# A change to a kernel

A Trainium2 kernel in raw Bass. Each change is traced through the code before it is run; then its result is given, and at the end why.

## The inputs

From the reference program:

~~~python
D_MODEL = 1024
BATCH = 1
SEQ = 256
DEPTH = 2
HEAD_DIM = 64
NSA_HEADS = 8
NSA_GROUPS = 2
CMP_BLOCK = 32
CMP_STRIDE = 16
CMP_HIDDEN = 256
SEL_BLOCK = 64
SEL_TOPK = 8
NSA_WINDOW = 512
SWA_HEADS = 8
SWA_GROUPS = 2
SWA_WINDOW = 128
FOX_HEADS = 8
FOX_GATE_BIAS = 3.0
Q_BLOCK = 128
REL_BUCKETS = 32
REL_MAX_DIST = 128
D_FF = 2816
N_BRANCH = 3
LN_EPS = 1e-5
DN_ALPHA = (2 * DEPTH) ** 0.25
DN_BETA = (8 * DEPTH) ** -0.25
W_A = NSA_HEADS * HEAD_DIM
KV_A = NSA_GROUPS * HEAD_DIM
W_B = SWA_HEADS * HEAD_DIM
KV_B = SWA_GROUPS * HEAD_DIM
W_C = FOX_HEADS * HEAD_DIM
D_IN = W_A + 6 * KV_A + 3 * NSA_HEADS + W_B + 2 * KV_B + 3 * W_C + FOX_HEADS
N_MIXERS = 2
SSD_D_INNER = 2 * D_MODEL
SSD_HEAD_DIM = 64
SSD_N_HEADS = SSD_D_INNER // SSD_HEAD_DIM
SSD_N_GROUPS = 4
SSD_HEADS_PER_GROUP = SSD_N_HEADS // SSD_N_GROUPS
SSD_D_STATE = 128
SSD_D_CONV = 4
SSD_CHUNK = 128
SSD_CONV_DIM = SSD_D_INNER + 2 * SSD_N_GROUPS * SSD_D_STATE
ATT_HEAD_DIM = 64
ROPE_THETA = 500000.0
def setup_inputs(seed=0):
    out = dict(first_inputs(seed))
    for name, value in second_inputs(seed + 1).items():
        if name != "x":
            out[name + "_2"] = value
    return out
def setup_inputs(seed=0):
    import zlib
    import numpy as np
    out = dict(_drawn_inputs(seed))
    spreads = {}
    factors = {'cmp_pe_k': 28.302,
     'cmp_pe_v': 5.167,
     'swa_sinks': 7.675,
     'fox_b_f': 39.64,
     'b_gate': 51.826,
     'ssd_conv_b_2': 3.151,
     'ssd_d_2': 30.103,
     'ssd_norm_w_2': 5.033,
     'moe_b_router_group_2': 18.366,
     'moe_b_router_expert_2': 6.492}
    for name, (base, spread) in spreads.items():
        noise = np.random.default_rng([zlib.crc32(name.encode()), seed]).standard_normal(out[name].shape)
        drawn = base * np.exp(spread * noise) if base else spread * noise
        out[name] = jnp.asarray(drawn.astype(out[name].dtype))
    for name, factor in factors.items():
        out[name] = (out[name] * factor).astype(out[name].dtype)
    return out
~~~

## The kernel

This version passes the check below. Parts that the changes do not touch are left out, as marked.

~~~python
from contextlib import ExitStack
import numpy as np
import concourse.bass as bass
from concourse import mybir
F32 = mybir.dt.float32
F32R = mybir.dt.float32r
I32 = mybir.dt.int32
ALU = mybir.AluOpType
ACT = mybir.ActivationFunctionType
AX = mybir.AxisListType.X
P = 128
D = 1024
# ... lines 13 to 16 left out
HD = 64
SCALE = HD ** -0.5
NEG = -1e30
D_FF = 2816
CHUNK = 256
# ... lines 22 to 25 left out
NC_CMP = 15
# ... lines 27 to 37 left out
    def __init__(self, sem, credit=0):
        self.sem = sem
        self.base = credit
        self.issued = credit
    def one(self):
        self.issued += 1
        return 1
    def at(self, n):
        return self.base + n
class Chain:
    def __init__(self, sem):
        self.sem = sem
        self.n = 0
    def link(self, eng, ins):
        self.n += 1
        ins.then_inc(self.sem, 1)
        eng.wait_ge(self.sem, self.n)
class WeightStream:
# ... lines 56 to 63 left out
    def slot(self, pos):
        return self.ring[:, pos % RING, :]
# ... lines 66 to 84 left out
    def ready(self, pe, pos):
        pe.wait_ge(self.landed[pos % RING], self.value[pos])
def cols8(ap):
    return ap.rearrange("p (k n) -> p k n", k=8)
# ... lines 89 to 132 left out
        self.ident = sb("ident", [P, P])
# ... lines 134 to 136 left out
        self.tiny = sb("tiny", [P, 64])
        self.taken = 0
        self.etaken = 0
        self.ps = ctx.enter_context(nc.psum_tensor("ps", [P, 8, 512], F32))
# ... lines 141 to 147 left out
        self.small = self.counted("small_loads_landed")
# ... lines 149 to 182 left out
        self.aux_pe = self.counted("aux_tensor_steps")
        self.aux_act = self.counted("aux_scalar_steps")
        self.aux_dve = self.counted("aux_vector_steps")
# ... lines 186 to 208 left out
    def take(self, n):
        v = self.arena[:, self.taken:self.taken + n]
        self.taken += n
        assert self.taken <= 14600, self.taken
        return v
# ... lines 214 to 218 left out
def window(view, offset, dims):
    return bass.AP(view.tensor, view.offset + offset, [view.ap[0]] + dims)
def setup_stage(c):
    nc, a, ps = c.nc, c.a, c.ps
# ... lines 223 to 229 left out
    with nc.Block() as block:
        @block.sync
        def _(sp):
            sp.dma_start(c.x[:, :, :], a["x"][0].rearrange("(t p) n -> p t n", p=P)).then_inc(c.small.sem, 16)
            sp.dma_start(c.ident[:, :], a["c_ident"]).then_inc(c.small.sem, 16)
            sp.dma_start(rb[0:32, :], a["rel_bias"]).then_inc(c.small.sem, 16)
            sp.dma_start(onehot[0:32, :], a["c_onehot"]).then_inc(c.small.sem, 16)
            sp.dma_start(bmask[0:16, :], a["c_bmask"]).then_inc(c.small.sem, 16)
            sp.dma_start(E_v[:, 16, :], a["c_causal"]).then_inc(c.small.sem, 16)
            sp.dma_start(c.tri[:, :, :], a["c_tri"]).then_inc(c.small.sem, 16)
            sp.dma_start(c.tiny[:, 0:2], a["c_cols"]).then_inc(c.small.sem, 16)
# ... lines 241 to 246 left out
        def _(pe):
            pe.wait_ge(c.small.sem, 16 * 8)
# ... lines 249 to 255 left out
        def _(dve):
            dve.memset(c.ones[:, :], 1.0)
            dve.memset(c.zeros[:, :], 0.0)
            dve.memset(c.tiny[:, 2:3], 0.0).then_inc(s.used, RING)
            dve.memset(c.tiny[:, 3:4], 0.0).then_inc(c.h_full.sem, 4)
            dve.memset(c.tiny[:, 8:9], 0.0).then_inc(c.units_done.sem, UNITS)
            dve.memset(c.tiny[:, 4:8], 0.0).then_inc(c.setup_dve.sem, 1)
# ... lines 263 to 297 left out
def flip_bias_stage(c):
# ... lines 299 to 302 left out
    with c.nc.Block() as block:
        @block.sync
        def _(sp):
            sp.dma_start(flip, c.a["c_flip"]).then_inc(c.small.sem, 16)
        @block.tensor
        def _(pe):
            pe.wait_ge(c.bias_landed.sem, 16)
            pe.wait_ge(c.small.sem, c.small.at(16))
            for h in range(N_TILES):
# ... lines 312 to 314 left out
                pe.matmul(c.ps[:, h % 8, 0:384], flip, E_v[:, h, :], start=True, stop=True).then_inc(c.aux_pe.sem, c.aux_pe.one())
        @block.vector
        def _(dve):
            for h in range(0, N_TILES, 2):
                dve.wait_ge(c.aux_pe.sem, c.aux_pe.at(h + 1))
                dve.tensor_copy(E_v[:, h, :], c.ps[:, h % 8, 0:384]).then_inc(c.aux_dve.sem, c.aux_dve.one())
        @block.scalar
        def _(act):
            for h in range(1, N_TILES, 2):
                act.wait_ge(c.aux_pe.sem, c.aux_pe.at(h + 1))
                act.activation(E_v[:, h, :], c.ps[:, h % 8, 0:384], ACT.Copy).then_inc(c.aux_act.sem, c.aux_act.one())
# ... lines 326 to 340 left out
def mlp_programs(c, mlp, load_norm, load_first, w_parts, x_parts, h_parts, hid, sg):
    nc, ps, s = c.nc, c.ps, c.stream
# ... lines 343 to 361 left out
    with nc.Block() as block:
# ... lines 363 to 368 left out
        def _(pe):
# ... lines 370 to 373 left out
            def chunk(i, n):
                for u, (slot, half, b) in enumerate(units(n)):
                    pe.wait_ge(c.w_split.sem, i * 6 * BODY + c.w_split.at(6 * n + u + 1))
                    w = [part(b, which, slot) for which in range(2)]
                    if u < 4:
# ... lines 379 to 381 left out
                        for k in range(KT):
                            for of_w, of_x in PARTS:
                                mm = pe.matmul(ps[:, 4 + m % 4, u % 2 * S:(u % 2 + 1) * S], w[of_w][:, k, :],
                                               x_parts[of_x][:, k, :], start=(k == 0 and (of_w, of_x) == PARTS[0]),
                                               stop=(k == KT - 1 and (of_w, of_x) == PARTS[-1]))
                    else:
                        pe.wait_ge(c.h_full.sem, i * TURN + c.h_full.at(2 * n + half + 1))
                        for t in range(TT):
                            for cols in range(2):
                                for of_w, of_h in PARTS:
                                    mm = pe.matmul(ps[:, 2 * t + cols, :], h_parts[of_h][:, half, t * P:(t + 1) * P],
                                                   w[of_w][:, cols * 512:(cols + 1) * 512], start=False, stop=False)
                    mm.then_inc(c.units_done.sem, 1)
# ... lines 395 to 399 left out
        def _(act):
            load_norm(act)
            def chunk(i, n):
                for u, (slot, half, b) in enumerate(units(n)):
# ... lines 404 to 406 left out
                    act.activation(part(b, 0, slot), source(slot, half), ACT.Copy).then_inc(c.w_hi.sem, 1)
# ... lines 408 to 412 left out
            for part_k in range(4):
                k = slice(2 * part_k, 2 * part_k + 2)
                act.activation(x_parts[0][:, k, :], c.xT[:, k, :], ACT.Copy).then_inc(c.x_hi.sem, 1)
# ... lines 416 to 453 left out
def norm_stage(c, weight, last=False):
    nc, ps, s = c.nc, c.ps, c.stream
# ... lines 456 to 459 left out
    with nc.Block() as block:
# ... lines 461 to 468 left out
        def _(dve):
            ch = c.dve_chain
            for t in range(TT):
# ... lines 472 to 474 left out
                for half in range(2):
                    ins = dve.bn_stats(stats[:, t, half, :], c.x[:, t, half * 512:(half + 1) * 512])
# ... lines 477 to 479 left out
            for t in range(TT):
                dve.wait_ge(c.std.sem, c.std.at(t + 1))
                ch.link(dve, dve.reciprocal(rstd[:, t, 0:1], rstd[:, t, 1:2]))
                ch.link(dve, dve.tensor_scalar(c.x[:, t, :], c.x[:, t, :], mv[:, t, 0:1], rstd[:, t, 0:1], ALU.subtract, ALU.mult))
                if t == 0:
                    dve.wait_ge(c.norm_loaded.sem, c.norm_loaded.at(0))
                ch.link(dve, dve.tensor_tensor(c.x[:, t, :], c.x[:, t, :], c.norm[:, 0, :], ALU.mult))
                dve.tensor_tensor(c.x[:, t, :], c.x[:, t, :], c.norm[:, 1, :], ALU.add).then_inc(c.x_new.sem, c.x_new.one())
        @block.scalar
        def _(act):
# ... lines 490 to 492 left out
            if not last:
                for t in range(TT):
                    act.wait_ge(c.xT_ps.sem, c.xT_ps.at(t + 1))
                    act.activation(c.xT[:, :, t * P:(t + 1) * P],
                                   ps[:, 4 + 2 * t:6 + 2 * t, :].rearrange("p b (k n) -> p (b k) n", k=4), ACT.Copy)
        @block.tensor
        def _(pe):
            if not last:
                for t in range(TT):
                    pe.wait_ge(c.x_new.sem, c.x_new.at(t + 1))
                    for k in range(KT):
                        m = pe.transpose(ps[:, 4 + 2 * t + k // 4, (k % 4) * P:(k % 4 + 1) * P],
                                         c.x[:, t, k * P:(k + 1) * P], c.ident[:, :])
# ... lines 506 to 510 left out
    def __init__(self, products, copy, engine, needs=(), frees=0):
        self.products = products
        self.copy = copy
        self.engine = engine
        self.needs = needs
        self.frees = frees
def run_projections(c, groups, pe=None, act=None, dve=None, banks=(4, 5, 6, 7), owed=0):
# ... lines 518 to 522 left out
    for g, grp in enumerate(groups):
        bank = c.ps[:, banks[g % nb], :]
        if pe is not None:
# ... lines 526 to 528 left out
            for pos in grp.needs:
                s.ready(pe, pos)
# ... lines 531 to 550 left out
def copier(dst, src):
    def copy(eng, bank):
        if eng.engine == mybir.EngineType.Activation:
            return eng.activation(dst, src(bank), ACT.Copy)
        return eng.tensor_copy(dst, src(bank))
    return copy
def feature_tiles(c, pos, cols, dst, engine, frees=0):
# ... lines 558 to 560 left out
class Unit:
    def __init__(self, q, k, nk, bias, values, extra=None, sink=None):
# ... lines 563 to 565 left out
        self.bias = bias
# ... lines 567 to 569 left out
def attention_stage(c, units, raw, nm, lsum, before=None):
    nc, ps, s = c.nc, c.ps, c.stream
# ... lines 572 to 578 left out
    def blocks(u):
        if units[u].nk == NC_CMP:
            return [(0, 0, 0), (1, 0, P)]
        return [(0, 0, 0), (0, P, P), (1, 0, 2 * P)]
    with nc.Block() as block:
        @block.tensor
        def _(pe):
            for step in range(n + 3):
# ... lines 587 to 599 left out
                if 0 <= u < n:
# ... lines 601 to 605 left out
                    for slot, k0, col in blocks(u):
                        m = pe.transpose(ps[0:nk, 2 + u % 2, col:col + P], p[:, slot, k0:k0 + nk], c.ident[:, :])
# ... lines 608 to 622 left out
        def _(dve):
            ch = c.dve_chain
            for step in range(n + 4):
                u = step
                if u < n:
# ... lines 628 to 632 left out
                    ins = dve.scalar_tensor_tensor(sv, lay(u, ps[:, u % 2, :]), SCALE, un.bias, ALU.mult, ALU.add)
                    ins.then_inc(c.s_ready.sem, c.s_ready.one())
                    dve.wait_ge(c.s_ready.sem, c.s_ready.at(u + 1))
                    ch.link(dve, dve.tensor_reduce(mx[u % 2], sv, AX, ALU.max))
                    if un.sink is not None:
                        ins = dve.tensor_scalar(nm[:, u, :], mx[u % 2], -1.0, un.sink, ALU.mult, ALU.min)
                    else:
                        ins = dve.tensor_scalar(nm[:, u, :], mx[u % 2], -1.0, None, ALU.mult)
                    ins.then_inc(c.nm_ready.sem, c.nm_ready.one())
                u = step - 4
                if 0 <= u < n:
                    dve.wait_ge(c.o_ps.sem, c.o_ps.at(u + 1))
                    dve.tensor_copy(raw[:, u, :, :], ps[:, 4 + u % 2, 0:2 * HD].rearrange("p (s d) -> p s d", s=2)
                                    ).then_inc(c.o_raw.sem, c.o_raw.one())
        @block.scalar
        def _(act):
            for step in range(n + 2):
                u = step
                if u < n:
                    act.wait_ge(c.nm_ready.sem, c.nm_ready.at(u + 1))
                    sv = lay(u, sb_s[u % 3])
                    for slot in range(2):
                        ins = act.activation(sv[:, slot, :], sv[:, slot, :], ACT.Exp, bias=nm[:, u, slot:slot + 1],
                                             accum_out=lsum[:, u, slot:slot + 1])
                    ins.then_inc(c.p_ready.sem, c.p_ready.one())
                u = step - 2
                if 0 <= u < n:
# ... lines 660 to 664 left out
                    act.activation(sb_pT[u % 2][0:nk, 0:w], ps[0:nk, 2 + u % 2, 0:w], ACT.Copy
                                   ).then_inc(c.pt_ready.sem, c.pt_ready.one())
    c.next_stage()
def transpose_mix(c, rows, outT, n):
    def tensor(pe):
        for g in range(n // 2):
            if g >= 4:
                pe.wait_ge(c.mixT.sem, c.mixT.at(g - 3))
            for f in range(2 * g, 2 * g + 2):
                for t in range(TT):
                    m = pe.transpose(c.ps[:, 4 + g % 4, (f % 2) * S + t * P:(f % 2) * S + (t + 1) * P],
                                     rows[:, 1 - t, f * P:(f + 1) * P], c.ident[:, :])
            m.then_inc(c.mixT_ps.sem, c.mixT_ps.one())
    def scalar(act):
        for g in range(n // 2):
            act.wait_ge(c.mixT_ps.sem, c.mixT_ps.at(g + 1))
            act.activation(outT[:, 2 * g:2 * g + 2, :], c.ps[:, 4 + g % 4, :].rearrange("p (f n) -> p f n", f=2),
                           ACT.Copy).then_inc(c.mixT.sem, c.mixT.one())
    return tensor, scalar
class MixPlan:
    def __init__(self, c, l):
        s, a = c.stream, c.a
        w = a["w_in"][l]
        def pair(c0, i):
            def part(g, h):
                lo, src = (2 * h + g) * HD, c0 + 256 * g + (2 * i + h) * HD
                return (lambda v: cols8(v)[:, :, lo:lo + HD]), w[:, src:src + HD].rearrange("(k p) n -> p k n", p=P)
# ... lines 692 to 700 left out
        self.qc = [straight(2072 + CHUNK * i) for i in range(2)]
        self.kc = [straight(2584 + CHUNK * i) for i in range(2)]
        self.vc = [straight(3096 + CHUNK * i) for i in range(2)]
        self.gf = s.add(((lambda v: cols8(v)[:, :, 0:24]), w[:, 1280:1304].rearrange("(k p) n -> p k n", p=P)),
                        ((lambda v: cols8(v)[:, :, 24:32]), w[:, 3608:3616].rearrange("(k p) n -> p k n", p=P)))
        self.cw1 = [[s.add(col_piece(a[name][l][r * D:(r + 1) * D, :], 0)) for r in range(2)]
                    for name in ("cmp_k_w1", "cmp_v_w1")]
        self.cw2 = s.add(((lambda v: v[:, 0:P].rearrange("p (j n) -> p j n", j=2)), a["cmp_k_w2"][l].rearrange("(j p) n -> p j n", p=P)),
                         ((lambda v: v[:, P:2 * P].rearrange("p (j n) -> p j n", j=2)), a["cmp_v_w2"][l].rearrange("(j p) n -> p j n", p=P)))
        self.proj_end = len(s.loads)
        self.br = []
        self.gate = []
        for b, name in enumerate(("w_br_a", "w_br_b", "w_br_c")):
            self.br.append([s.add(row_piece(a[name][l], r * 2 * P)) for r in range(2)])
            self.gate.append([s.add(col_piece(a["w_gate"][l], b * D + CHUNK * i)) for i in range(4)])
        self.out = [s.add(row_piece(a["w_out"][l], r * 2 * P)) for r in range(4)]
        self.end = len(s.loads)
def mix_buffers(c):
    c.taken = 0
    b = {}
    b["qT"] = c.take(12 * S).rearrange("p (i n) -> p i n", i=12)
    b["kT"] = c.take(7 * S).rearrange("p (i n) -> p i n", i=7)
    b["v"] = c.take(3 * 2 * P).rearrange("p (v t n) -> p v t n", v=3, t=2)
    b["vc"] = c.take(2 * 512).rearrange("p (t n) -> p t n", t=2)
# ... lines 725 to 731 stand in the diff
    b["bf"] = c.take(8)
    b["sinks"] = c.take(8)
    b["bgate"] = c.take(24)
    b["lf"] = c.take(16).rearrange("p (t n) -> p t n", t=2)
    b["lt"] = c.take(32).rearrange("p (k t n) -> p k t n", k=2, t=2)
    b["cT"] = c.take(2 * S).rearrange("p (k n) -> p k n", k=2)
    b["G"] = c.take(48).rearrange("p (s n) -> p s n", s=2)
    b["nm"] = c.take(2 * N_UNITS).rearrange("p (u s) -> p u s", s=2)
    b["lsum"] = c.take(2 * N_UNITS).rearrange("p (u s) -> p u s", s=2)
    b["es"] = c.take(16).rearrange("p (u s) -> p u s", s=2)
    b["raw"] = c.take(N_UNITS * 2 * HD).rearrange("p (u s d) -> p u s d", u=N_UNITS, s=2)
    return b
def mix_projection_stage(c, plan, b, l):
    nc, s, a = c.nc, c.stream, c.a
    def pair_tiles(pos, i0, last):
        def cols(k, j):
            return cols8(s.slot(pos))[:, k, j * P:(j + 1) * P]
        return feature_tiles(c, pos, cols, b["qT"][:, i0:i0 + 2, :], "act", 1)
    def straight_tiles(pos, dst):
        return feature_tiles(c, pos, lambda k, j: cols8(s.slot(pos))[:, k, j * P:(j + 1) * P], dst, "act", 1)
    def kv_tile(pos, ik, iv):
        w = cols8(s.slot(pos))
# ... lines 754 to 759 left out
    def compress_input():
        w = cols8(s.slot(plan.cmp))
        return Group(lambda bank: [[(bank[64 * par:64 * par + 64, q * P:(q + 1) * P], w[:, k, q * HD:(q + 1) * HD],
                                     c.xT[:, k, par:S:2]) for k in range(KT)] for q in range(4) for par in range(2)],
                     copier(b["z2"], lambda bank: bank), "dve", (plan.cmp,), 1)
    def value_rows(pos, i):
        w = cols8(s.slot(pos))
        return Group(lambda bank: [[(bank[:, t * S:(t + 1) * S], c.xT[:, k, t * P:(t + 1) * P], w[:, k, :])
                                    for k in range(KT)] for t in range(TT)],
                     copier(b["vc"][:, :, i * CHUNK:(i + 1) * CHUNK], lambda bank: bank.rearrange("p (t n) -> p t n", t=2)),
                     "dve", (pos,), 1)
    wgf = cols8(s.slot(plan.gf))
# ... lines 772 to 775 left out
              + kv_tile(plan.slc, 0, 0) + kv_tile(plan.win, 1, 1)
              + [pair_tiles(plan.qb[i], 4 + 2 * i, False) for i in range(2)] + kv_tile(plan.kvb, 2, 2)
              + [straight_tiles(plan.qc[i], b["qT"][:, 8 + 2 * i:10 + 2 * i, :]) for i in range(2)]
              + [straight_tiles(plan.kc[i], b["kT"][:, 3 + 2 * i:5 + 2 * i, :]) for i in range(2)]
              + [value_rows(plan.vc[i], i) for i in range(2)] + [gf])
    with nc.Block() as block:
        @block.sync
        def _(sp):
            s.issue(sp, plan.cw1[0][0] + AHEAD)
        @block.tensor
        def _(pe):
            _, owed = run_projections(c, groups, pe=pe)
            settle(c, pe, owed)
        @block.scalar
        def _(act):
            for dst, src in ((b["pe"], a["c_pe"][l]), (b["bf"], a["fox_b_f"][l].partition_broadcast(P)),
                             (b["sinks"], a["swa_sinks"][l].partition_broadcast(P)), (b["bgate"], a["c_bgate"][l])):
                act.dma_start(dst, src).then_inc(c.small.sem, 16)
            run_projections(c, groups, act=act)
        @block.vector
        def _(dve):
            run_projections(c, groups, dve=dve)
    c.small.issued += 64
# ... lines 799 to 830 stand in the diff
            pe.wait_ge(c.aux_act.sem, c.aux_act.at(3))
            for g in range(2):
                for j in range(2):
                    pe.matmul(ps[64 * g:64 * g + 64, 7, 0:NC_CMP], w2[:, 0, j, :], hidT[:, 0, j, g * NC_CMP:(g + 1) * NC_CMP],
                              start=(j == 0), stop=(j == 1))
            for g in range(2):
                for j in range(2):
                    pe.matmul(ps[0:NC_CMP, 7, 64 + g * HD:64 + (g + 1) * HD], hidT[:, 1, j, g * NC_CMP:(g + 1) * NC_CMP],
                              w2[:, 1, j, :], start=(j == 0), stop=(j == 1))
            pe.drain().then_inc(c.aux_pe.sem, c.aux_pe.one())
            pe.drain().then_inc(s.used, 1)
# ... lines 842 to 875 stand in the diff
            dve.tensor_copy(b["kcT"], ps[:, 7, 0:NC_CMP])
            dve.tensor_copy(b["vcmp"][0:NC_CMP, :, :], ps[0:NC_CMP, 7, 64:64 + 2 * HD].rearrange("p (g n) -> p g n", g=2))
    c.next_stage()
def mix_units(c, b):
    def bias(h):
        return window(c.E[:, :], h * 384, [[P, 2], [1, S]])
    units = []
    for branch in range(3):
        for h in range(8):
            g, i = h // 4, h % 4
            lo = 64 * g
            q = (lambda t, i=i, lo=lo: b["qT"][lo:lo + 64, i, t * P:(t + 1) * P])
            if branch < 2:
                units.append(Unit(q, b["kT"][lo:lo + 64, branch, :], S, bias(h),
                                  [b["v"][:, branch, t, g * HD:(g + 1) * HD] for t in range(TT)]))
            else:
                units.append(Unit(q, b["kcT"][lo:lo + 64, :], NC_CMP, window(c.E[:, :], h * 384 + 31, [[P, 2], [16, NC_CMP]]),
                                  [b["vcmp"][0:NC_CMP, g, :]]))
    for h in range(8):
        g, i = h // 4, h % 4
        lo = 64 * g
        q = (lambda t, i=i, lo=lo: b["qT"][lo:lo + 64, 4 + i, t * P:(t + 1) * P])
        units.append(Unit(q, b["kT"][lo:lo + 64, 2, :], S, bias(8 + h),
                          [b["v"][:, 2, t, g * HD:(g + 1) * HD] for t in range(TT)], sink=b["sinks"][:, h:h + 1]))
    for h in range(8):
        i, lo = h // 2, 64 * (h % 2)
        q = (lambda t, i=i, lo=lo: b["qT"][lo:lo + 64, 8 + i, t * P:(t + 1) * P])
        extra = (lambda t, h=h: [(b["cT"][0:8, 0, t * P:(t + 1) * P], c.ident[0:8, h:h + 1].to_broadcast([8, S])),
                                 (c.ident[0:8, h:h + 1].to_broadcast([8, P]), b["cT"][0:8, 1, :])])
        units.append(Unit(q, b["kT"][lo:lo + 64, 3 + i, :], S, bias(16),
# ... lines 906 to 909 left out
def mix_combine_stage(c, b):
    nc = c.nc
    raw, nm, lsum, es, G = b["raw"], b["nm"], b["lsum"], b["es"], b["G"]
    rows = c.arena[:, 0:2 * 1536].rearrange("p (s n) -> p s n", s=2)
    outT_v = raw[:, 0:24, :, :].rearrange("p u s d -> p (u s d)").rearrange("p (f n) -> p f n", f=12)
    tensor, scalar = transpose_mix(c, rows, outT_v, 12)
    with nc.Block() as block:
        @block.vector
        def _(dve):
            ch = c.dve_chain
            dve.tensor_tensor(es, nm[:, 24:32, :], spread(b["sinks"], 2), ALU.subtract).then_inc(c.aux_dve.sem, c.aux_dve.one())
            dve.wait_ge(c.aux_act.sem, c.aux_act.at(1))
            ch.link(dve, dve.tensor_tensor(lsum[:, 24:32, :], lsum[:, 24:32, :], es, ALU.add))
            ch.link(dve, dve.tensor_scalar(lsum, lsum, 1e-30, None, ALU.max))
            ch.link(dve, dve.reciprocal(lsum, lsum))
            ch.link(dve, dve.tensor_scalar(lsum[:, 16:24, 1], lsum[:, 16:24, 1], c.tiny[:, 0:1], None, ALU.mult))
            for br, col in ((0, 1), (1, 2), (2, 0)):
                gv = bass.AP(G.tensor, G.offset + col, [G.ap[0], [3, 8], [24, 2]])
                ins = dve.tensor_tensor(lsum[:, 8 * br:8 * br + 8, :], lsum[:, 8 * br:8 * br + 8, :], gv, ALU.mult)
            ch.link(dve, ins)
            def head_rows(m):
                return rows[:, :, m * 512:(m + 1) * 512].rearrange("p s (h d) -> p h s d", h=8)
            def scaled(dst, u0):
                return dve.tensor_tensor(dst, raw[:, u0:u0 + 8, :, :], spread(lsum[:, u0:u0 + 8, :], HD), ALU.mult)
# ... lines 934 to 936 left out
            scaled(raw[:, 8:16, :, :], 8)
            ch.link(dve, scaled(raw[:, 16:24, :, :], 16))
            ch.link(dve, dve.tensor_tensor(raw[:, 8:16, :, :], raw[:, 8:16, :, :], raw[:, 16:24, :, :], ALU.add))
            dve.tensor_tensor(head_rows(0), head_rows(0), raw[:, 8:16, :, :], ALU.add).then_inc(c.mix.sem, c.mix.one())
        @block.scalar
        def _(act):
            act.wait_ge(c.aux_dve.sem, c.aux_dve.at(1))
            act.activation(es, es, ACT.Exp).then_inc(c.aux_act.sem, c.aux_act.one())
# ... lines 945 to 951 left out
def mix_merge_stage(c, plan, b, outT, load_norm):
    nc, s, ps = c.nc, c.stream, c.ps
# ... lines 954 to 956 left out
    with nc.Block() as block:
# ... lines 958 to 961 left out
        def _(pe):
            for g in range(24):
# ... lines 964 to 967 left out
                if f == 0:
                    for pos in plan.br[br]:
                        s.ready(pe, pos)
                if f % 2 == 0:
                    s.ready(pe, plan.gate[br][f // 2])
                w = cols8(s.slot(plan.gate[br][f // 2]))
# ... lines 974 to 984 left out
            for r in range(4):
                s.ready(pe, plan.out[r])
# ... lines 987 to 997 left out
        def _(act):
            load_norm(act)
            for g in range(24):
# ... lines 1001 to 1003 left out
                act.activation(sgm[g % 2], ps[:, 4 + g % 4, 0:S], ACT.Sigmoid, bias=b["bgate"][:, g:g + 1]
                               ).then_inc(c.gate_act.sem, c.gate_act.one())
        @block.vector
        def _(dve):
            ch = c.dve_chain
            for g in range(24):
# ... lines 1010 to 1014 left out
                else:
                    tmp = tmps[g % 2]
                    dve.wait_ge(c.merged.sem, c.merged.at(g - 1))
                    ch.link(dve, dve.tensor_tensor(tmp, out, sgm[g % 2], ALU.mult))
                    dve.tensor_tensor(mT[:, f, :], mT[:, f, :], tmp, ALU.add).then_inc(c.merged.sem, c.merged.one())
    c.next_stage()
def token_mix(c, plan, l, load_norm):
# ... lines 1022 to 1024 left out
    attention_stage(c, mix_units(c, b), b["raw"], b["nm"], b["lsum"])
    outT = mix_combine_stage(c, b)
    mix_merge_stage(c, plan, b, outT, load_norm)
class SsdPlan:
    def __init__(self, c):
        s, a = c.stream, c.a
        w = a["ssd_w_in_2"][0]
        self.z = [s.add(col_piece(w, CHUNK * i)) for i in range(8)]
        self.xbc = [s.add(col_piece(w, 2048 + CHUNK * i)) for i in range(12)]
# ... lines 1034 to 1037 left out
def ssd_mixer(c, plan, load_norm):
    nc, s, ps, a = c.nc, c.stream, c.ps, c.a
# ... lines 1040 to 1062 left out
    def z_group(i):
        w = cols8(s.slot(plan.z[i]))
# ... lines 1065 to 1068 left out
    with nc.Block() as block:
        @block.sync
        def _(sp):
            for dst, src in ((cols[:, 0:152], a["c_ssd"]), (dtb, a["ssd_dt_bias_2"][0].partition_broadcast(P)),
                             (alog, a["ssd_a_log_2"][0].partition_broadcast(P))):
                sp.dma_start(dst, src).then_inc(c.small.sem, 16)
            s.issue(sp, plan.proj_end + AHEAD)
        @block.tensor
        def _(pe):
            owed = 0
            for g in range(8 + 24):
# ... lines 1080 to 1086 left out
                if is_z:
                    s.ready(pe, plan.z[g])
                    w = cols8(s.slot(plan.z[g]))
                    tiles = [(ps[:, bank, j * S:(j + 1) * S], j) for j in range(2)]
                    free = 1
                else:
                    i = g - 8
                    if i % 2 == 0:
                        s.ready(pe, plan.xbc[i // 2])
                    w = cols8(s.slot(plan.xbc[i // 2]))
# ... lines 1097 to 1107 left out
            s.ready(pe, plan.dt)
            w = cols8(s.slot(plan.dt))
# ... lines 1110 to 1119 left out
        def _(act):
# ... lines 1121 to 1124 left out
            for i in range(24):
                act.wait_ge(c.by_dve.sem, c.by_dve.at(i + 1))
                act.activation(xbc[:, i, :], conv[i % 2], ACT.Silu).then_inc(c.aux_act.sem, c.aux_act.one())
        @block.vector
        def _(dve):
            ch = c.dve_chain
            dve.wait_ge(c.small.sem, c.small.at(48))
            for i in range(24):
                dve.wait_ge(c.proj_full.sem, c.proj_full.at(8 + i + 1))
                if i >= 2:
                    dve.wait_ge(c.aux_act.sem, c.aux_act.at(i - 1))
                u, y = ps[:, 4 + i % 4, 0:S], conv[i % 2]
                ch.link(dve, dve.tensor_scalar(y, u, conv_w[:, i, 3:4], conv_b[:, i:i + 1], ALU.mult, ALU.add))
                for k in (2, 1, 0):
                    d = 3 - k
                    ins = dve.scalar_tensor_tensor(y[:, d:S], u[:, 0:S - d], conv_w[:, i, k:k + 1], y[:, d:S], ALU.mult, ALU.add)
                    if k:
                        ch.link(dve, ins)
                ins.then_inc(c.by_dve.sem, c.by_dve.one())
# ... lines 1144 to 1148 left out
    with nc.Block() as block:
        @block.scalar
        def _(act):
            ch = c.act_chain
            act.wait_ge(c.aux_dve.sem, c.aux_dve.at(1))
            ch.link(act, act.activation(dt1, dt1, ACT.Exp, scale=-1.0))
            act.activation(alog, alog, ACT.Exp).then_inc(c.aux_act.sem, c.aux_act.one())
            act.activation(dt1, dt1, ACT.Ln, bias=c.ones[:, 0:1]).then_inc(c.aux_act.sem, c.aux_act.one())
        @block.vector
        def _(dve):
            ch = c.dve_chain
            dve.scalar_tensor_tensor(dt1, dt, -1.0, dt, ALU.mult, ALU.max).then_inc(c.aux_dve.sem, c.aux_dve.one())
            dve.wait_ge(c.aux_act.sem, c.aux_act.at(2))
            ch.link(dve, dve.scalar_tensor_tensor(dt, dt, 0.0, dt1, ALU.max, ALU.add))
            dve.scalar_tensor_tensor(da, dt, -1.0, bass.AP(alog.tensor, alog.offset, [alog.ap[0], [0, 2], [1, 32]]),
                                     ALU.mult, ALU.mult).then_inc(c.aux_dve.sem, c.aux_dve.one())
# ... lines 1165 to 1170 left out
            for g in range(PG):
                dve.wait_ge(c.aux_pe.sem, c.aux_pe.at(g + 1))
                dve.tensor_tensor(cb[:, g, 0:S], ps[:, 4 + g % 4, 0:S], c.tri[:, 0, :], ALU.mult)
                dve.tensor_tensor(cb[:, g, S:384], ps[:, 4 + g % 4, S:384], c.tri[:, 1, P:S], ALU.mult).then_inc(c.by_dve.sem, c.by_dve.one())
            dve.wait_ge(c.aux_pe.sem, c.aux_pe.at(5))
# ... lines 1176 to 1179 left out
        def _(pe):
# ... lines 1181 to 1187 left out
            for g in range(PG):
                pe.matmul(ps[:, 4 + g, 0:S], xbc[:, 16 + g, 0:P], xbc[:, 20 + g, :], start=True, stop=True)
                pe.matmul(ps[:, 4 + g, S:384], xbc[:, 16 + g, P:S], xbc[:, 20 + g, P:S], start=True, stop=True
                          ).then_inc(c.aux_pe.sem, c.aux_pe.one())
            pe.wait_ge(c.aux_dve.sem, c.aux_dve.at(2))
# ... lines 1193 to 1198 left out
            m.then_inc(c.aux_pe.sem, c.aux_pe.one())
    c.next_stage()
    with nc.Block() as block:
# ... lines 1202 to 1220 left out
        def _(dve):
            ch = c.dve_chain
            for step in range(NH + 3):
# ... lines 1224 to 1236 left out
                if h >= 0 and h % 2 == 1:
                    i = h // 2
                    dve.wait_ge(c.o_ps.sem, c.o_ps.at(h + 1))
                    ins = dve.scalar_tensor_tensor(xbc[:, i, :], xbc[:, i, :], dskip[:, i:i + 1], ps[:, 2 + i % 2, 0:S], ALU.mult, ALU.add)
                    ins.then_inc(c.o_raw.sem, c.o_raw.one())
# ... lines 1242 to 1251 left out
    with nc.Block() as block:
# ... lines 1253 to 1256 left out
        def _(act):
            load_norm(act)
            for i in range(16):
                act.activation(xbc[:, i, :], zT[:, i, :], ACT.Square).then_inc(c.aux_act.sem, c.aux_act.one())
# ... lines 1261 to 1264 left out
        def _(pe):
            for g in range(PG):
                for i in range(4):
                    pe.wait_ge(c.aux_act.sem, c.aux_act.at(4 * g + i + 1))
                    m = pe.matmul(ps[:, 4 + g, 0:S], c.ones[:, :], xbc[:, 4 * g + i, :], start=(i == 0), stop=(i == 3))
                m.then_inc(c.aux_pe.sem, c.aux_pe.one())
# ... lines 1271 to 1282 left out
        def _(dve):
            ch = c.dve_chain
            for g in range(PG):
                dve.wait_ge(c.aux_pe.sem, c.aux_pe.at(g + 1))
# ... lines 1287 to 1291 left out
                for i in range(4):
                    k = 4 * g + i
                    ins = dve.scalar_tensor_tensor(zT[:, k, :], zT[:, k, :], norm_w[:, k:k + 1], rstd, ALU.mult, ALU.mult)
                ins.then_inc(c.mix.sem, c.mix.one())
# ... lines 1296 to 1310 left out
def router_stage(c, plan, l):
    nc, s, ps, a = c.nc, c.stream, c.ps, c.a
# ... lines 1313 to 1320 left out
    bias = c.take(36)
# ... lines 1322 to 1331 left out
    with nc.Block() as block:
        @block.sync
        def _(sp):
            sp.dma_start(bias[:, 0:4], a["moe_b_router_group_2"][l].partition_broadcast(P)).then_inc(c.small.sem, 16)
            sp.dma_start(bias[:, 4:36], a["moe_b_router_expert_2"][l].partition_broadcast(P)).then_inc(c.small.sem, 16)
            sp.dma_start(first, a["c_first"]).then_inc(c.small.sem, 16)
            sp.dma_start(iota, a["c_iota"]).then_inc(c.small.sem, 16)
            s.issue(sp, plan.router_end + AHEAD)
            sp.wait_ge(c.aux_dve.sem, c.aux_dve.at(7))
# ... lines 1341 to 1344 left out
        def _(pe):
# ... lines 1346 to 1351 left out
            m.then_inc(c.aux_pe.sem, c.aux_pe.one())
            settle(c, pe, 1)
            pe.wait_ge(c.aux_dve.sem, c.aux_dve.at(2))
# ... lines 1355 to 1358 left out
            m.then_inc(c.aux_pe.sem, c.aux_pe.one())
            pe.wait_ge(c.aux_dve.sem, c.aux_dve.at(5))
# ... lines 1361 to 1363 left out
            pe.transpose(ps[0:1, 7, 0:P], most[:, 0:1], c.ident[:, :]).then_inc(c.aux_pe.sem, c.aux_pe.one())
        @block.scalar
        def _(act):
            act.wait_ge(c.aux_dve.sem, c.aux_dve.at(1))
            act.activation(eg, eg, ACT.Exp).then_inc(c.aux_act.sem, c.aux_act.one())
            act.wait_ge(c.aux_dve.sem, c.aux_dve.at(3))
            act.activation(sc[:, 5, :], sc[:, 5, :], ACT.Exp).then_inc(c.aux_act.sem, c.aux_act.one())
        @block.vector
        def _(dve):
# ... lines 1373 to 1381 left out
            dve.wait_ge(c.small.sem, c.small.at(64))
            dve.wait_ge(c.aux_pe.sem, c.aux_pe.at(1))
# ... lines 1384 to 1387 left out
            dve.tensor_tensor(eg, lg[:, :, 0:4], over(sc[:, 0, :], 1, 4), ALU.subtract).then_inc(c.aux_dve.sem, c.aux_dve.one())
            do(dve.tensor_scalar(og, og, 1.0, -NEG, ALU.subtract, ALU.mult))
            for t in range(TT):
                ins = dve.tensor_tensor(e32[:, t, :].rearrange("p (g n) -> p g n", g=4), lg[:, t, 4:36].rearrange("p (g n) -> p g n", g=4),
                                        spread(o1[:, t, 0:4], 8), ALU.add)
            do(ins)
            dve.wait_ge(c.aux_act.sem, c.aux_act.at(1))
# ... lines 1395 to 1399 left out
            dve.tensor_tensor(mask, o1, o2, ALU.add).then_inc(c.aux_dve.sem, c.aux_dve.one())
            dve.tensor_tensor(sc[:, 5, :], sc[:, 0, :], sc[:, 3, :], ALU.subtract).then_inc(c.aux_dve.sem, c.aux_dve.one())
            dve.wait_ge(c.aux_act.sem, c.aux_act.at(2))
# ... lines 1403 to 1406 left out
            dve.tensor_tensor(w32, o1, over(sc[:, 6, :], 1, 32), ALU.mult).then_inc(c.aux_dve.sem, c.aux_dve.one())
            dve.wait_ge(c.aux_pe.sem, c.aux_pe.at(2))
# ... lines 1409 to 1412 left out
            dve.tensor_reduce(most[:, 0:1], slots[:, :, 0:32], mybir.AxisListType.XY, ALU.max).then_inc(c.aux_dve.sem, c.aux_dve.one())
            dve.wait_ge(c.aux_pe.sem, c.aux_pe.at(3))
            do(dve.tensor_copy(gT[0:32, :], ps[0:32, 5, 0:S]))
            do(dve.tensor_reduce(most[0:1, 2:3], ps[0:1, 7, 0:P], AX, ALU.max))
            dve.tensor_copy(sT[0:32, :], ps[0:32, 5, S:2 * S]).then_inc(c.aux_dve.sem, c.aux_dve.one())
            dve.tensor_scalar(c.over[0:1, 0:1], most[0:1, 2:3], float(SLOTS), None, ALU.is_ge).then_inc(c.aux_dve.sem, c.aux_dve.one())
# ... lines 1419 to 1423 left out
def experts_stage(c, mlp, l, load_norm, slots, iota):
    nc, ps, s = c.nc, c.ps, c.stream
# ... lines 1426 to 1462 left out
    with nc.Block() as block:
# ... lines 1464 to 1569 left out
        def _(act):
# ... lines 1571 to 1574 left out
            def packed():
# ... lines 1576 to 1580 left out
                def tokens_out(count):
                    act.wait_ge(K.gathered, count)
                    act.activation(xe, ps[:, 4:6, :].rearrange("p b (k n) -> p (b k) n", k=4), ACT.Copy).then_inc(K.xe_full, 1)
                tokens_out(1)
                with act.Fori(0, TURNS) as i:
# ... lines 1586 to 1589 left out
                    act.activation(hT, ps[:, 6, :].rearrange("p (j n) -> p j n", j=4), ACT.Copy).then_inc(K.hT_full, 1)
                    tokens_out(i + 2)
                    act.wait_ge(s.used, i * RING + (p0 + RING))
                    act.activation(y[:, 512:D], ps[:, 6, :], ACT.Copy).then_inc(K.y_full[1], 1)
# ... lines 1594 to 1651 left out
def dilated_mixer(c, plan, load_norm):
    nc, s, ps, a = c.nc, c.stream, c.ps, c.a
# ... lines 1654 to 1656 left out
    raw = c.take(24 * 2 * HD).rearrange("p (u s d) -> p u s d", u=24, s=2)
# ... lines 1658 to 1690 left out
    with nc.Block() as block:
        @block.sync
        def _(sp):
            for dst, src in ((masks, a["c_dilated"]), (rotm, a["c_rot"]), (pos_i, a["positions_2"][0].partition_broadcast(P))):
                sp.dma_start(dst, src).then_inc(c.small.sem, 16)
# ... lines 1696 to 1701 left out
        def _(act):
            run_projections(c, groups, act=act)
            act.wait_ge(c.aux_dve.sem, c.aux_dve.at(2))
# ... lines 1705 to 1707 left out
        def _(dve):
            ch = c.dve_chain
            dve.wait_ge(c.small.sem, c.small.at(48))
            ch.link(dve, dve.tensor_copy(ang, pos_i))
            ch.link(dve, dve.tensor_scalar(ang, ang, c.tiny[:, 1:2], None, ALU.mult))
            for out, shift in ((sinT, 0.0), (cosT, 0.25)):
# ... lines 1714 to 1720 left out
                dve.tensor_scalar(out, red, -3.1415925, None, ALU.max).then_inc(c.aux_dve.sem, c.aux_dve.one())
    c.small.issued += 48
    c.next_stage()
    with nc.Block() as block:
        @block.tensor
        def _(pe):
            for i in range(24):
                if i >= 4:
                    pe.wait_ge(c.by_dve.sem, c.by_dve.at(i - 3))
                pe.matmul(ps[:, 4 + i % 4, 0:S], rotm, qk[:, i, :], start=True, stop=True).then_inc(c.aux_pe.sem, c.aux_pe.one())
        @block.vector
        def _(dve):
            ch = c.dve_chain
            for i in range(24):
                dve.wait_ge(c.aux_pe.sem, c.aux_pe.at(i + 1))
                ins = dve.tensor_tensor(rot[:, (i % 2) * S:(i % 2 + 1) * S], ps[:, 4 + i % 4, 0:S], sinT, ALU.mult)
                ins.then_inc(c.by_dve.sem, c.by_dve.one())
# ... lines 1738 to 1758 left out
    with nc.Block() as block:
# ... lines 1760 to 1763 left out
        def _(dve):
# ... lines 1765 to 1769 left out
            for g in range(3):
                ins = dve.tensor_tensor(w[:, g, :], top, nmv[:, g, :], ALU.subtract)
            ins.then_inc(c.aux_dve.sem, c.aux_dve.one())
            dve.wait_ge(c.aux_act.sem, c.aux_act.at(1))
# ... lines 1774 to 1777 left out
            for g in range(3):
                ins = dve.tensor_tensor(w[:, g, :], w[:, g, :], den, ALU.mult)
            do(ins)
            hr = rows.rearrange("p s (h d) -> p h s d", h=8)
            for g in range(3):
                rg = raw[:, 8 * g:8 * g + 8, :, :]
                ins = dve.tensor_tensor(hr if g == 0 else rg, rg, spread(w[:, g, :].rearrange("p (u s) -> p u s", s=2), HD), ALU.mult)
            do(ins)
            do(dve.tensor_tensor(raw[:, 8:16, :, :], raw[:, 8:16, :, :], raw[:, 16:24, :, :], ALU.add))
            dve.tensor_tensor(hr, hr, raw[:, 8:16, :, :], ALU.add).then_inc(c.mix.sem, c.mix.one())
        @block.scalar
        def _(act):
            load_norm(act)
            act.wait_ge(c.aux_dve.sem, c.aux_dve.at(1))
            act.activation(w, w, ACT.Exp).then_inc(c.aux_act.sem, c.aux_act.one())
# ... lines 1793 to 1924 left out
~~~

## The check

Each version is built for the chip and then run in the instruction-level simulator with its race detector on. The run must end, and the outputs must be finite and agree with the reference within bounds. A version can fail by a data race, a semaphore race, a deadlock, NaN or inf, wrong values, a read of memory that it has not written, or a refusal by the build. The simulator fills memory that was never written with NaN and refuses most reads of bytes that still belong to an earlier tile.

## Change 1, to the kernel above

~~~diff
--- before.py
+++ after.py
@@ -725,7 +725,7 @@
     b["z2"] = c.take(4 * P)
     b["gf"] = c.take(2 * 32).rearrange("p (t n) -> p t n", t=2)
     b["hidT"] = c.take(2 * 2 * 30).rearrange("p (v j n) -> p v j n", v=2, j=2)
-    b["hb"] = c.take(4)
+    b["hrow"] = c.take(CHUNK)
     b["kcT"] = c.take(15)
     b["vcmp"] = c.take(2 * HD).rearrange("p (g n) -> p g n", g=2)
     b["pe"] = c.take(32)
@@ -799,32 +799,33 @@
     c.next_stage()
 def mix_small_stage(c, plan, b):
     nc, s, ps = c.nc, c.stream, c.ps
-    z2, hidT = b["z2"], b["hidT"]
+    z2, hidT, hrow = b["z2"], b["hidT"], b["hrow"]
+    zc = window(b["raw"], 0, [[16 * 2 * NC_CMP, 2], [2 * NC_CMP, 16], [1, 2 * NC_CMP]])
     with nc.Block() as block:
         @block.sync
         def _(sp):
             s.issue(sp, plan.proj_end + AHEAD)
         @block.tensor
         def _(pe):
-            pe.wait_ge(c.small.sem, c.small.at(0))
-            for v in range(2):
-                for r in range(2):
-                    s.ready(pe, plan.cw1[v][r])
-                for j in range(2):
-                    def w1(m):
-                        return cols8(s.slot(plan.cw1[v][m // 8]))[:, m % 8, j * P:(j + 1) * P]
-                    for m in range(16):
-                        pe.matmul(ps[:, 4 + v, j * 32:j * 32 + 30], w1(m), window(z2, v * 2 * P + m, [[P, 2], [8, NC_CMP]]),
-                                  start=(m == 0), stop=(m == 15))
-                    for m in range(16):
-                        mm = pe.matmul(ps[:, 4 + v, j * 32 + 30:j * 32 + 31], w1(m), b["pe"][:, v * 16 + m:v * 16 + m + 1],
-                                       start=(m == 0), stop=(m == 15))
-                mm.then_inc(c.aux_pe.sem, c.aux_pe.one())
+            pe.wait_ge(c.aux_dve.sem, c.aux_dve.at(1))
+            for m in range(16):
+                for v in range(2):
+                    if m % 8 == 0:
+                        s.ready(pe, plan.cw1[v][m // 8])
+                    mm = pe.matmul(ps[64 * v:64 * v + 2 * NC_CMP, 4 + v, 0:CHUNK], zc[:, v, m, :], cols8(s.slot(plan.cw1[v][m // 8]))[:, m % 8, :],
+                                   start=(m == 0), stop=(m == 15))
+            mm.then_inc(c.aux_pe.sem, c.aux_pe.one())
             pe.wait_ge(c.aux_dve.sem, c.aux_dve.at(3))
             for t in range(TT):
                 mm = pe.matmul(ps[0:8, 6, 0:S], b["lf"][:, t, :], c.tri[:, t, :], start=(t == 0), stop=(t == 1))
                 if t == 0:
                     mm.then_inc(s.used, 4)
+            mm.then_inc(c.aux_pe.sem, c.aux_pe.one())
+            pe.wait_ge(c.aux_act.sem, c.aux_act.at(2))
+            for v in range(2):
+                r = slice(64 * v, 64 * v + 2 * NC_CMP)
+                for j in range(2):
+                    mm = pe.transpose(ps[:, 4 + v, j * 32:j * 32 + 2 * NC_CMP], hrow[r, j * P:(j + 1) * P], c.ident[r, r])
             mm.then_inc(c.aux_pe.sem, c.aux_pe.one())
             s.ready(pe, plan.cw2)
             w2 = s.slot(plan.cw2).rearrange("p (v j n) -> p v j n", v=16, j=2)
@@ -842,34 +843,37 @@
         @block.scalar
         def _(act):
             ch = c.act_chain
-            act.wait_ge(c.aux_dve.sem, c.aux_dve.at(1))
+            act.wait_ge(c.aux_dve.sem, c.aux_dve.at(2))
             ch.link(act, act.activation(b["lt"][:, 1, :, :], b["lt"][:, 1, :, :], ACT.Exp, scale=-1.0))
             act.activation(b["lt"][:, 1, :, :], b["lt"][:, 1, :, :], ACT.Ln, bias=c.ones[:, 0:1]).then_inc(c.aux_act.sem, c.aux_act.one())
+            act.wait_ge(c.aux_pe.sem, c.aux_pe.at(1))
             for v in range(2):
-                act.wait_ge(c.aux_pe.sem, c.aux_pe.at(v + 1))
-                for j in range(2):
-                    ins = act.activation(b["hb"][:, 2 * v + j:2 * v + j + 1], ps[:, 4 + v, j * 32 + 30:j * 32 + 31], ACT.Copy)
-                ch.link(act, ins)
-                for j in range(2):
-                    ins = act.activation(hidT[:, v, j, :], ps[:, 4 + v, j * 32:j * 32 + 30], ACT.Gelu_apprx_tanh,
-                                         bias=b["hb"][:, 2 * v + j:2 * v + j + 1])
-                ins.then_inc(c.aux_act.sem, c.aux_act.one())
+                r = slice(64 * v, 64 * v + 2 * NC_CMP)
+                ins = act.activation(hrow[r, :], ps[r, 4 + v, 0:CHUNK], ACT.Gelu_apprx_tanh)
+            ins.then_inc(c.aux_act.sem, c.aux_act.one())
+            act.wait_ge(c.aux_pe.sem, c.aux_pe.at(3))
+            act.activation(hidT, ps[:, 4:6, 0:64].rearrange("p v (j n) -> p v j n", j=2)[:, :, :, 0:2 * NC_CMP],
+                           ACT.Copy).then_inc(c.aux_act.sem, c.aux_act.one())
             for t in range(TT):
                 act.activation(b["G"][:, 1 - t, :], b["gf"][:, t, 0:24], ACT.Sigmoid)
         @block.vector
         def _(dve):
             ch = c.dve_chain
             dve.wait_ge(c.small.sem, c.small.at(0))
+            for v in range(2):
+                ins = dve.tensor_tensor(window(b["raw"], v * 16 * 2 * NC_CMP, [[2 * NC_CMP, 16], [NC_CMP, 2], [1, NC_CMP]]),
+                                        window(z2, v * 2 * P, [[1, 16], [P, 2], [8, NC_CMP]]),
+                                        window(b["pe"], v * 16, [[1, 16], [0, 2], [0, NC_CMP]]), ALU.add)
+            ins.then_inc(c.aux_dve.sem, c.aux_dve.one())
             for t in range(TT):
                 ins = dve.tensor_tensor(b["lt"][:, 0, t, :], b["gf"][:, t, 24:32], b["bf"], ALU.add)
             ch.link(dve, ins)
             dve.scalar_tensor_tensor(b["lt"][:, 1, :, :], b["lt"][:, 0, :, :], -1.0, b["lt"][:, 0, :, :], ALU.mult, ALU.max).then_inc(c.aux_dve.sem, c.aux_dve.one())
             ch.link(dve, dve.tensor_scalar(b["sinks"], b["sinks"], -1.0, None, ALU.mult))
-            dve.memset(c.tiny[:, 8:9], 0.0).then_inc(c.aux_dve.sem, c.aux_dve.one())
             dve.wait_ge(c.aux_act.sem, c.aux_act.at(1))
             dve.scalar_tensor_tensor(b["lf"], b["lt"][:, 0, :, :], 0.0, b["lt"][:, 1, :, :], ALU.min, ALU.subtract
                                      ).then_inc(c.aux_dve.sem, c.aux_dve.one())
-            dve.wait_ge(c.aux_pe.sem, c.aux_pe.at(3))
+            dve.wait_ge(c.aux_pe.sem, c.aux_pe.at(2))
             for k, sign in enumerate((1.0, -1.0)):
                 dve.tensor_scalar(b["cT"][0:8, k, :], ps[0:8, 6, 0:S], sign / SCALE, None, ALU.mult)
             dve.wait_ge(c.aux_pe.sem, c.aux_pe.at(4))
~~~

### Trace

1. Hunks in order.
   - `mix_buffers`: `hb` (4 columns) becomes `hrow` (256).
   - `mix_small_stage` head: `zc` is a view of `b["raw"]`, 2 x 16 x 30 columns.
   - PE: the `small` wait goes and `aux_dve` at(1) comes in. The hidden product is now token-major, in bank 4 rows 0:30 and bank 5 rows 64:94. After the `lf` product come four transposes into banks 4 and 5.
   - ACT: waits become `aux_dve` at(2), `aux_pe` at(1) and at(3). Gelu writes `hrow`, then one Copy fills `hidT`.
   - DVE: two adds build `zc` and count as increment 1. The memset is gone, and the `cT` wait drops from at(3) to at(2).

2. Space. Columns: `qT` 3072, `kT` 1792, `v` 768, `vc` 1024 give 6656. `z2` 512, `gf` 64, `hidT` 120, `hrow` 256, `kcT` 15, `vcmp` 128, `pe` 32 give 7783. `bf`, `sinks`, `bgate`, `lf`, `lt` add 88, giving 7871. `cT` 512, `G` 48, `nm` 80, `lsum` 80, `es` 16 give 8607. `mix_units` shows 24 + 8 + 8 = 40 units, so `raw` is 5120 and the total is 13727 columns, 54908 bytes. The assert allows 14600, or 58400 bytes. Any further `take` before the next reset would sit in lines left out. `rows` in the combine stage is columns 0:3072, exactly `qT`, so the shift of later buffers leaves it alone.

3. Does the `zc` add compute the right operand? Output offset is `v*480`, dims [30,16],[15,2],[1,15]. Input `z2` is offset `v*256`, dims [1,16],[128,2],[8,15]. For v=0, m=0, g=0, n=0: column 0 to column 0. For m=7, g=1, n=3: input 7+128+24=159, output 210+15+3=228. Last for v=1: input 256+15+128+112=511, inside `z2`'s 512, and output 480+450+15+14=959, inside `raw`. The bias index is `v*16+m`, at most 31, inside `pe`. `zc[:, v, m, :]` starts at 480v+30m with 30 columns, the same layout. All three DVE operands are [128,16,2,15], in SBUF, starting at partition 0.

4. Is the algebra unchanged? The old form was the sum over m of W_m^T z_m, plus the sum of W_m^T pe_m as the Gelu bias. The new one is the sum of (z_m + pe_m)^T W_m, token-major, then Gelu without bias. Weight block m is still row piece `m // 8`, slice `m % 8`, now all 256 columns. Equal up to rounding.

5. Who orders the operands of `zc`? `z2` was written by DVE in the previous block. `b["pe"]` came by DMA; the previous stage adds 64 to `small.issued`, and DVE still runs `dve.wait_ge(c.small.sem, c.small.at(0))` before the add. PE no longer reads `pe` directly, so its removed wait guarded nothing left. Only the v=1 add carries the increment; does that cover v=0? VectorE's queue is strict FIFO, so the second add's completion follows the first's. PE waits at(1) before m=0. `raw` itself is next written by the attention stage, in a later block.

6. PE accumulation. m=0 v=0 waits on `cw1[0][0]`; m=0 v=1 on `cw1[1][0]`; m=8 on `cw1[0][1]` and `cw1[1][1]`; m=15 stops both. Two groups are open together. Can one `start` clear the other's written bits? The clear covers one bank times the written quadrants per the PSUM page, and these are bank 4 quadrant 0 and bank 5 quadrant 2. Disjoint. Operands: stationary [128,30], moving [128,256] (1 KiB of PSUM row), output 30 rows at start 0 or 64, both column-tile starts.

7. Could the four interleaved weight waits hang? All four slots used to be held until `then_inc(s.used, 4)` on the first `lf` matmul, and they still are. SP issues through `proj_end + AHEAD` with no new dependence on `used`. The ready order 0, 2, 1, 3 only waits on loads already needed, and no slot is overwritten before the release.

8. Counters.
   - `aux_dve`: zc 1, lt 2, lf 3.
   - `aux_act`: Ln 1, second Gelu 2, hidT Copy 3.
   - `aux_pe`: hidden 1, lf product 2, transposes 3, drain 4.
   
   Run: DVE posts 1 and 2. ACT passes at(2) and posts Ln as 1. DVE passes `aux_act` at(1) and posts 3. PE posts 1 from its products, passes `aux_dve` at(3), posts 2, then waits `aux_act` at(2). ACT needs only `aux_pe` at(1) for that. PE transposes and posts 3; ACT copies and posts 3; PE goes on past the existing at(3). No cycle. Each semaphore has one incrementing engine, and stage totals stay 3, 3 and 4.

9. The removed memset sat between `sinks` and the `aux_act` wait. The `sinks` negation has its own chain link, and nobody waited for the old count 2 alone. `lt` slot 1 is produced by increment 2, and ACT's Exp now waits for exactly 2.

10. Gelu. `ps[r, 4+v, 0:256]` to `hrow[r, :]`, with r = 0:30 and 64:94 on both sides. The first Gelu carries no increment; ScalarE is a strict FIFO one-element-per-cycle pipe, so the second's completion covers it. PE writes bank 6 meanwhile: no shared bank.

11. Transposes. Input `hrow[r, j*128:...]` is [30,128], identity `c.ident[r, r]` is the 30 x 30 diagonal block at 64:94 for v=1, and the output is [128,30]. Both operands start at partition 0, or both at 64. Can the two row tiles collide? v=0 writes only bank 4 and v=1 only bank 5. The write over the old hidden sums follows `aux_act` at(2), after both Gelu reads. DVE's `cT` read is bank 6, after `aux_pe` at(2), while PE is in 4, 5 and later 7.

12. Does the ACT Copy read gaps? Shape [128,2,2,30] takes columns 0:30 and 32:62 of banks 4 and 5. The transposes write precisely those on all 128 partitions, so columns 30, 31, 62 and 63 are skipped. `hidT` has the same shape, and its column g*15+n matches the consumers' `g * NC_CMP`. The removed `act_chain` link guarded `hb`, which no printed line still names.

13. Weighing: no printed line leaves a fault. The riskiest access is the PE transpose overwriting banks 4 and 5 beside the Gelu reads, closed by `pe.wait_ge(c.aux_act.sem, c.aux_act.at(2))`. The PE read of `zc` is closed by `aux_dve.at(1)`. Residual doubt lies in the arena `take` calls left out and builder handling of 30-row operands at partition 64. The forecast is a pass.

Verdict before the run: it passes the check (chance of passing: 90 in 100).

### Result

The version passed the check.

## Why change 1 passed

A near version failed with a data race:

~~~text
PsumBankConflict: PSUM bank conflict (core 0): PE WRITE(ps) and the earlier PE WRITE(ps) both use PSUM bank 5, partitions 0-31, and nothing orders them: the earlier instruction is PE instruction #1725 and engine PE is only synchronized with PE instructions through #1721. PSUM collision: two Tensor Engine matmuls from different row tiles (stationary operands at SBUF partitions 0 and 64, tiling mode 32x128) write the same PSUM bank quadrant (partitions 0-127 and 0-127) without ordering. The PE array runs different row tiles of one tiling mode concurrently; on trn2 this is NRT error 1004 (PSUM_COLLISION) at 4 or more fp32 columns per matmul and silently wrong sums at 1-2 columns.
[cut]
~~~

From that version to this one:

~~~diff
--- before.py
+++ after.py
@@ -826,5 +826,5 @@
                 r = slice(64 * v, 64 * v + 2 * NC_CMP)
                 for j in range(2):
-                    mm = pe.transpose(ps[:, 5, (2 * v + j) * 32:(2 * v + j) * 32 + 2 * NC_CMP], hrow[r, j * P:(j + 1) * P], c.ident[r, r])
+                    mm = pe.transpose(ps[:, 4 + v, j * 32:j * 32 + 2 * NC_CMP], hrow[r, j * P:(j + 1) * P], c.ident[r, r])
             mm.then_inc(c.aux_pe.sem, c.aux_pe.one())
             s.ready(pe, plan.cw2)
@@ -853,5 +853,5 @@
             ins.then_inc(c.aux_act.sem, c.aux_act.one())
             act.wait_ge(c.aux_pe.sem, c.aux_pe.at(3))
-            act.activation(hidT, ps[:, 5, 0:P].rearrange("p (v j n) -> p v j n", v=2, j=2)[:, :, :, 0:2 * NC_CMP],
+            act.activation(hidT, ps[:, 4:6, 0:64].rearrange("p v (j n) -> p v j n", j=2)[:, :, :, 0:2 * NC_CMP],
                            ACT.Copy).then_inc(c.aux_act.sem, c.aux_act.one())
             for t in range(TT):
~~~

The easiest place to break was the transpose back from token-major. `hrow[r, j * P:(j + 1) * P]` starts at partition 0 for v=0 and at 64 for v=1, so the two pairs use different PE row tiles, and each output covers all 128 partitions. Nothing orders one pair against the other.

The line that keeps it right is the output `ps[:, 4 + v, j * 32:j * 32 + 2 * NC_CMP]`: v=0 writes only bank 4, v=1 only bank 5. The two transposes inside one bank share a row tile.

The near version wrote all four through `ps[:, 5, (2 * v + j) * 32:...]`. Its message names bank 5, stationary operands at partitions 0 and 64, and outputs on partitions 0-127. The pair is likely a v=0 and a v=1 transpose. Disjoint columns gave no protection.

The rule is in the message and in the Trainium skill's PSUM page: different row tiles may not write one bank quadrant at the same time. At 30 fp32 columns per transpose, both put the result on trn2 at error 1004. The chip behaviour of these versions is not run.

The second hunk moves ACT's Copy to `ps[:, 4:6, 0:64]`, so it reads exactly the two banks written. The overwrite of the hidden sums is ordered by `pe.wait_ge(c.aux_act.sem, c.aux_act.at(2))`.

The trace in hindsight. The forecast was right. Step 11 decided it: it asked whether the two row tiles could collide and closed that with bank 4 for v=0 and bank 5 for v=1, which is exactly the difference from the near version. The recounts hold: 13727 columns against 14600, last `z2` index 511, last `zc` index 959, and stage totals 3, 3 and 4. Step 13 ranked the overwrite beside the Gelu reads as riskiest, while the near run points at the row-tile pair. The pass settles, for the build and simulator, the doubt over 30-row operands at partition 64 and over `take` calls left out. Steps 2, 7 and 9 touch lines left out, for the arena, SP issue and the other waiters.

To carry over. When a change adds matmuls or transposes whose SBUF operands start at different partitions (here 0 and 64) with fewer than 128 rows, check that no two of them from different row tiles of one tiling mode write the same PSUM bank and quadrant without a wait or an explicit drain between them. Disjoint columns and program order on PE do not suffice.
